# A change to a kernel

A Trainium2 kernel in raw Bass. Each change is traced through the code before it is run; then its result is given, and at the end why.

## The inputs

From the reference program:

~~~python
D_MODEL = 1024
BATCH = 1
SEQ = 512
DEPTH = 1
N_MIXERS = 2
N_META = 16
FOX_HEADS = 16
FOX_HEAD_DIM = D_MODEL // FOX_HEADS
FOX_Q_BLOCK = 128
HGRN_EXPAND = 128
HGRN_HEADS = D_MODEL // HGRN_EXPAND
HGRN_DK = HGRN_EXPAND
HGRN_DV = D_MODEL // HGRN_HEADS
HGRN_CHUNK = 64
FFN_HIDDEN = -(-8 * D_MODEL // (3 * 256)) * 256
N_FOX = (DEPTH + N_MIXERS - 1) // N_MIXERS
N_HGRN = DEPTH // N_MIXERS
EPS = 1e-6
CHUNK = 64
D_CONV = D_MODEL
CONV_K = 31
SSM_EXPAND = 2
D_INNER = SSM_EXPAND * D_MODEL
SSM_HEADDIM = 64
SSM_HEADS = D_INNER // SSM_HEADDIM
SSM_GROUPS = 4
SSM_HPG = SSM_HEADS // SSM_GROUPS
SSM_STATE = 128
SSM_CONV_K = 4
N_BRANCHES = 2
IN_GLU = 2 * D_CONV
IN_Z = D_INNER
IN_XBC = D_INNER + 2 * SSM_GROUPS * SSM_STATE
IN_DT = SSM_HEADS
IN_GATE = N_BRANCHES * D_MODEL
D_IN_PROJ = IN_GLU + IN_Z + IN_XBC + IN_DT + IN_GATE
MOE_GROUPS = 8
MOE_EXPERTS_PER_GROUP = 8
N_EXPERTS = MOE_GROUPS * MOE_EXPERTS_PER_GROUP
MOE_TOP_K = 2
D_FF_EXPERT = D_MODEL // 2
def setup_inputs(seed=0):
    out = dict(first_inputs(seed))
    for name, value in second_inputs(seed + 1).items():
        if name != "x":
            out[name + "_2"] = value
    return out
def setup_inputs(seed=0):
    import zlib
    import numpy as np
    out = dict(_drawn_inputs(seed))
    spreads = {}
    factors = {'attn_norm': 6.557,
     'ffn_norm': 3.544,
     'fox_q_norm': 8.0,
     'fox_k_norm': 8.0,
     'b_ada_2': 2.958,
     'norm1_g_2': 7.913,
     'cv_dw_b_2': 8.0,
     'cv_ln_g_2': 8.0,
     'cv_ln_b_2': 8.0,
     'ssm_conv_b_2': 8.0,
     'd_skip_2': 168.803,
     'ssm_norm_g_2': 8.0,
     'norm2_g_2': 6.317,
     'b_grp_2': 8.0,
     'b_er_2': 8.0,
     'final_g_2': 23.86}
    for name, (base, spread) in spreads.items():
        noise = np.random.default_rng([zlib.crc32(name.encode()), seed]).standard_normal(out[name].shape)
        drawn = base * np.exp(spread * noise) if base else spread * noise
        out[name] = jnp.asarray(drawn.astype(out[name].dtype))
    for name, factor in factors.items():
        out[name] = (out[name] * factor).astype(out[name].dtype)
    return out
~~~

## The kernel

This version passes the check below. Parts that the changes do not touch are left out, as marked.

~~~python
from collections import namedtuple
from contextlib import ExitStack
import numpy as np
import concourse.bass as bass
from concourse import mybir
F32 = mybir.dt.float32
U32 = mybir.dt.uint32
I32 = mybir.dt.int32
F32R = mybir.dt.float32r
ALU = mybir.AluOpType
ACT = mybir.ActivationFunctionType
AX = mybir.AxisListType.X
# ... lines 13 to 23 left out
CONST_COLS = [("ident", 128), ("ones", 128), ("bones", 128), ("ustrict", 128), ("cmask", 128), ("smask", 128),
# ... lines 25 to 35 left out
CO, CN = offsets(CONST_COLS)
PO, PN = offsets(PARAM_COLS)
# ... lines 38 to 57 left out
        self.ps, self.full, self.free = ps, full, free
# ... lines 59 to 72 left out
        self.engine, self.seen = engine, {}
# ... lines 74 to 142 left out
    ps.before = list(ps.count)
# ... lines 144 to 149 left out
    ps.turn = 0
# ... lines 151 to 250 left out
def weight_table(a, RG, RR, wf, wdt, sem):
# ... lines 252 to 341 left out
    for t, (_, raw) in enumerate(grans):
        _, nk, n = raw.shape
# ... lines 344 to 347 left out
def granule_uses(ps, gr_used):
# ... lines 349 to 358 left out
    for c in range(2):
        for _ in range(3):
# ... lines 361 to 365 left out
    for half, (k0, nk) in enumerate(HALVES):
# ... lines 367 to 369 left out
        for c in range(2):
            for _ in range(4):
# ... lines 372 to 385 left out
    for c in range(2):
        for _ in range(4):
# ... lines 388 to 393 left out
def build_program(nc, a):
    with ExitStack() as ctx:
# ... lines 396 to 400 left out
        for name, off, n in [(f"r{off}", off, n) for off, n in PARTS_AT] + [("ring_r", 32768 + 2 * WC, 2 * WC)]:
            with ExitStack() as under:
                if off:
                    under.enter_context(nc.sbuf_tensor("before_" + name, [128, off], F32))
# ... lines 405 to 407 left out
        CS = ctx.enter_context(nc.sbuf_tensor("consts_sb", [128, CN], F32))
# ... lines 409 to 411 left out
        PS = ctx.enter_context(nc.psum_tensor("ps", [128, 8, 512], F32))
        RR = parts["ring_r"]
        PSF = PS[:, :, :].rearrange("p a b -> p (a b)")
        ps = Banks(PS, full, free)
        bank_table(ps)
        def C(name, r0=0, r1=128):
            at, n = CO[name]
            return CS[r0:r1, at:at + n]
# ... lines 420 to 422 left out
        def pc(name, k):
            at, _ = PO[name]
# ... lines 425 to 434 left out
        ident, ones, bones = C("ident"), C("ones"), C("bones")
# ... lines 436 to 439 left out
        last_gran = {ld: t for t, (ld, _) in enumerate(grans)}
# ... lines 441 to 534 left out
        def released(i):
# ... lines 536 to 544 left out
            n = [n for n, (ld, _) in ada_load.items() if ld == i][0]
# ... lines 546 to 554 left out
        before9 = [[ld.value for ld in loads if ld.slot is s] for _, s in ring9]
# ... lines 556 to 570 left out
        XH = [Split(hidH, hidL, lambda k, k0=k0: (sem["hid_lo"], k0 + k + 1)) for k0, _ in HALVES]
# ... lines 572 to 578 left out
        def pe(e):
# ... lines 580 to 614 left out
            def sum_rows(name, nk, segs, *keys):
                for k in range(nk):
                    sum_row(name, k, nk, segs, TMP[k % 2], [ps(*key) for key in keys], ones)
# ... lines 618 to 636 left out
                for k in range(8):
                    g = 32 * (k % 4)
                    m = e.matmul(u.ap[g:g + 32], hnm[:, k, :], raw[:, k, :], start=k < 4, stop=k >= 4)
                m.then_inc(u.full, 1)
            def head_norm(stage, j):
                i = norm_at(stage, j)[0]
                if i is not None:
                    w.wait_ge(sem["nsq"], i + 1)
                    for seg, (s0, n) in enumerate(SEGL if i < 8 else SEGT):
                        u = ps("nm", i, seg)
                        w.wait_ge(u.free, u.n)
                        e.matmul(u.ap[:, :n], bones, TMP[i % 2][:, s0:s0 + n], start=True, stop=True).then_inc(u.full, 1)
            w.wait_ge(sem["const"], 16)
            sum_rows("x", 8, SEGL, ("x", 0), ("x", 1))
            for c in range(2):
                meta(ps("km", c), c, RG[:, c * WC:(c + 1) * WC].rearrange("p (k n) -> p k n", k=8))
                for nt in range(4 * c, 4 * c + 4):
                    whole("k", nt, X=XN)
                    head_norm("k", nt)
                um, u = ps("km", c), ps("ks", c)
                w.wait_ge(um.free, um.n + 1)
                w.wait_ge(u.free, u.n)
                for j in range(4):
                    m = e.matmul(u.ap[:, 16 * j:16 * j + 16], ADAP[:, j * 128:(j + 1) * 128], C("sel16"), start=True, stop=True)
                m.then_inc(u.full, 1)
                ada(c)
            whole("f", 0, X=Split(hnH, hnL, XN.ready), m=16)
            u = ps("f", 1)
            w.wait_ge(sem["param"], 16)
            w.wait_ge(u.free, u.n)
            for k in range(8):
                m = e.matmul(u.ap[0:16, :NM], wf[:, k, :], hnm[:, k, 0:NM], start=k == 0, stop=k == 7)
            m.then_inc(u.full, 1)
            for c in range(2):
                ld = grans[9 + 4 * c][0]
                meta(ps("vm", c), ld, RG[:, (ld % 2) * WC:(ld % 2 + 1) * WC].rearrange("p (k n) -> p k n", k=8))
                for kk in range(4):
                    _, wh, wl = granule()
                    for tt in range(4):
                        u = ps("v", c, tt)
                        sl = slice(tt * 128, (tt + 1) * 128)
                        if kk == 0:
                            w.wait_ge(u.free, u.n)
                        for k in range(2):
                            kx = 2 * kk + k
                            e.matmul(u.ap, hnH[:, kx, sl], wh[:, k, :], start=kx == 0, stop=False)
                            e.matmul(u.ap, hnL[:, kx, sl], wh[:, k, :], start=False, stop=False)
                            m = e.matmul(u.ap, hnH[:, kx, sl], wl[:, k, :], start=False, stop=kx == 7)
                        if kk == 3:
                            m.then_inc(u.full, 1)
                        elif tt == 3:
                            m.then_inc(sem["gr_used"], 1)
                    head_norm("v", 4 * c + kk)
                um, u = ps("vm", c), ps("vs", c)
                w.wait_ge(um.free, um.n + 1)
                w.wait_ge(u.free, u.n)
                e.matmul(u.ap[0:16], C("sel16"), ADAP, start=True, stop=True).then_inc(u.full, 1)
                ada(2 + c)
            for nt in range(8):
                whole("q", nt, X=XN)
                head_norm("q", nt)
                if nt % 4 == 3:
                    ada(4 + nt // 4)
            for nt in range(8):
                whole("g", nt, X=XN)
                if nt < 2:
                    head_norm("g", nt)
                if nt == 1:
                    ada(6)
            def scores(m):
                i, qt = divmod(m, 4)
                ln = NM + 128 * (qt + 1)
                n = min(ln, 512)
                w.wait_ge(sem["sdone"], m)
                w.wait_ge(sem["nrm"], 8 + i + 1)
                for hh in range(2):
                    r = slice(64 * hh, 64 * hh + 64)
                    ins = e.matmul(PS[:, 2 * hh, 0:n], qT[r, i, qt * 128:(qt + 1) * 128], kT[r, i, 0:n], start=True, stop=True)
                if ln > 512:
                    for hh in range(2):
# ... lines 717 to 722 stand in the diff
                w.wait_ge(u.free, u.n)
                for hh in range(2):
                    for j in range(m % 4 + 1):
                        ins = e.transpose(PS[:, 4 + hh, j * 128:(j + 1) * 128], PB[m % 3][hh][:, NM + 128 * j:NM + 128 * (j + 1)], ident)
                ins.then_inc(u.full, 1)
                u = ps("tm", m)
                w.wait_ge(u.free, u.n)
                for hh in range(2):
                    ins = e.transpose(u.ap[0:NM, hh * 128:(hh + 1) * 128], PB[m % 3][hh][:, 0:NM], ident)
                ins.then_inc(u.full, 1)
            def values(m):
                i, qt = divmod(m, 4)
                u = ps("o", i)
                if qt == 0:
                    w.wait_ge(u.free, u.n)
                for ut in (ps("t", m), ps("tm", m)):
                    w.wait_ge(ut.free, ut.n + 1)
                if m == 0:
                    w.wait_ge(ps("vs", 1).free, ps("vs", 1).n + 1)
                    for tt in range(4):
                        w.wait_ge(ps("v", 1, tt).free, ps("v", 1, tt).n + 1)
                for j in range(-1, qt + 1):
                    for hh in range(2):
                        h = 2 * i + hh
                        out = u.ap[64 * hh:64 * hh + 64, qt * 128:(qt + 1) * 128]
                        if j < 0:
                            ins = e.matmul(out, vm[:, 64 * h:64 * h + 64], PTM[m % 2][:, hh, :], start=True, stop=False)
                        else:
                            ins = e.matmul(out, v[:, j, 64 * h:64 * h + 64], PT[m % 2][:, hh, j * 128:(j + 1) * 128], start=False, stop=j == qt)
                ins.then_inc(pv_done(m)[0], 1)
            for b in range(8):
                w.wait_ge(free[b], ps.before[b])
# ... lines 755 to 760 stand in the diff
                    values(m - 3)
            for nt in range(8):
                whole("op", nt, X=XO)
                if nt % 4 == 3:
                    ada(7 + nt // 4)
            sum_rows("fn", 8, SEGT, ("fn",))
            for half, (k0, nk) in enumerate(HALVES):
                for nt in range(k0, k0 + nk):
                    whole("hg", nt, X=XF)
                    whole("hu", nt, X=XF)
                    if nt in (1, 3, 5):
                        ada(9 + nt // 2)
                for c in range(2):
                    for r in (0, 8):
                        for j in range(4):
                            u = ps("fo", half, 4 * c + j)
                            tile(u.ap, XH[half], u, k0=r, first=r == 0, last=r == 8)
            sum_rows("fin", 8, SEGT, ("fin",))
            sum_rows("n1", 8, SEGT, ("n1",))
            def conv_sum(k):
                u = ps("red")
                w.wait_ge(sem["cv"], k + 1)
                if k == 0:
                    w.wait_ge(u.free, u.n)
                m = e.matmul(u.ap, ones, cv[:, k, :], start=k == 0, stop=k == 7)
                if k == 7:
                    m.then_inc(u.full, 1)
            for q in range(4):
                for key in conv_tiles(q):
                    whole(*key, X=X1)
                if q == 0:
                    whole("dt", X=X1, m=32)
                if q == 1:
                    ud, u = ps("dt"), ps("dtt")
                    w.wait_ge(ud.free, ud.n + 1)
                    w.wait_ge(u.free, u.n)
                    for c in range(4):
                        m = e.transpose(u.ap[:, c * 32:c * 32 + 32], dtT[:, c * 128:(c + 1) * 128], C("ident", 0, 32)[:, 0:32])
                    m.then_inc(u.full, 1)
            for tt in range(4):
                u = ps("bt", tt)
                w.wait_ge(u.free, u.n)
                w.wait_ge(sem["bc"], 4)
                for g in range(4):
                    m = e.transpose(u.ap[:, g * 128:(g + 1) * 128], Bf[:, g, tt * 128:(tt + 1) * 128], ident)
                m.then_inc(u.full, 1)
            for k in range(4):
                conv_sum(k)
            whole("eg", 0, X=X1)
            conv_sum(4)
            conv_sum(5)
            u = ps("acc")
            w.wait_ge(sem["acs"], 1)
            w.wait_ge(u.free, u.n)
            for c in range(4):
                m = e.transpose(u.ap[0:32, c * 128:(c + 1) * 128], TK[:, 0, c * 32:(c + 1) * 32], ident)
            m.then_inc(u.full, 1)
            whole("eg", 1, X=X1)
            u = ps("sb")
            w.wait_ge(sem["acs"], 5)
            w.wait_ge(u.free, u.n)
            for c in range(4):
                m = e.transpose(u.ap[:, c * 32:c * 32 + 32], acsT[:, c * 128:(c + 1) * 128], C("ident", 0, 32)[:, 0:32])
            m.then_inc(u.full, 1)
            whole("eg", 2, X=X1)
            ub, u = ps("sb"), ps("sc")
            w.wait_ge(ub.free, ub.n + 1)
            w.wait_ge(u.free, u.n)
            e.matmul(u.ap[:, 0:128], ident[:, 127:128].broadcast_to([128, 128]), TK[:, 1, :], start=True, stop=True).then_inc(u.full, 1)
            conv_sum(6)
            conv_sum(7)
            whole("eg", 3, X=X1)
            sum_rows("ln", 8, SEGT, ("ln",))
            whole("eg", 4, X=X1)
            whole("eg", 5, X=X1)
            for nt in range(8):
                whole("co", nt, X=XC)
            def pair_b(g, i):
                p = 4 * g + i
                u = ps("yo", p)
# ... lines 841 to 857 left out
            def group_sum(g):
                u = ps("gn", g)
                for k in range(4):
                    sum_row(("gn", g), k, 4, SEGT, TMP[k % 2], [u], ones)
# ... lines 862 to 937 left out
            e.matmul(u.ap[:, 0:256], ones, PRE[:, 0:4, :].rearrange("p a b -> p (a b)"), start=False, stop=True)
            e.matmul(u.ap[:, 256:320], ones, PRE[:, 4, :], start=True, stop=True).then_inc(u.full, 1)
# ... lines 940 to 1005 left out
            def block(at, done):
                loop_wait(e, osem["gather"], done * 16)
                for k in range(8):
                    m = e.transpose(PS[:, 0, k * BLK:(k + 1) * BLK], OXG[:, k * 128:(k + 1) * 128], C("ident", 0, BLK)[:, 0:BLK])
# ... lines 1010 to 1012 left out
                for k in range(8):
                    e.matmul(PS[0:64, 1, :], OXT[:, k, :], cols(EW[0], 8)[:, k, :], start=k == 0, stop=k == 7)
                    m = e.matmul(PS[64:128, 1, :], OXT[:, k, :], cols(EW[1], 8)[:, k, :], start=k == 0, stop=k == 7)
                m.then_inc(osem["h"], 1)
                loop_wait(e, osem["hc"], done)
                for j in range(4):
                    m = e.transpose(PS[:, 2, j * 128:(j + 1) * 128], H13[0][:, j * 128:(j + 1) * 128], ident)
                m.then_inc(osem["ht"], 1)
                loop_wait(e, osem["mul"], done)
                for k in range(4):
                    for hh in range(2):
                        m = e.matmul(PS[64 * hh:64 * hh + 64, 3, :], HT[0][:, k, :], cols(EW[2], 4)[:, k, 512 * hh:512 * hh + 512], start=k == 0, stop=k == 3)
# ... lines 1025 to 1040 left out
        def act(e):
# ... lines 1042 to 1092 left out
            e.dma_start(CS[:, :], a["consts"]).then_inc(sem["const"], 16)
# ... lines 1094 to 1146 left out
            for m in range(32 + 3):
# ... lines 1148 to 1153 left out
                if 2 <= m < 34:
# ... lines 1155 to 1159 left out
                    evict(PT[m % 2][:, :, 0:at], u, ACT.Copy, src=PS[:, 4:6, 0:at])
# ... lines 1161 to 1181 left out
            for half, (k0, nk) in enumerate(HALVES):
# ... lines 1183 to 1196 left out
                for _ in range(16):
# ... lines 1198 to 1371 left out
            for c in range(2):
                for _ in range(8):
# ... lines 1374 to 1441 left out
            def block(at, done):
                loop_wait(e, osem["h"], done)
                e.activation(H13[0].rearrange("t (k p) -> t p k", k=4), PS[:, 1, :].rearrange("t (p k) -> t p k", k=4), ACT.Copy).then_inc(osem["hc"], 1)
                loop_wait(e, osem["ht"], done)
                e.activation(SL[0], cols(PS[:, 2, :], 4)[:, :, 0:64], ACT.Silu).then_inc(osem["silu"], 1)
# ... lines 1447 to 1461 left out
        def dve(e):
# ... lines 1463 to 1535 left out
            e.tensor_tensor_scan(cT, C("ones", 0, 16)[:, 0:1].broadcast_to([16, L]), FL[:, 1, :], 0.0, ALU.mult, ALU.subtract).then_inc(sem["cscan"], 1)
# ... lines 1537 to 1566 left out
                        ins.then_inc(sem["sdone"] if hh else d.next(), 1)
# ... lines 1568 to 1572 left out
                    w.wait_ge(sem["sdone"], m + 1)
# ... lines 1574 to 1697 left out
            for c in range(4):
                sl = slice(c * 128, (c + 1) * 128)
                e.tensor_tensor_scan(DT[:, 2, sl], C("ones", 0, 32), DT[:, 1, sl], 0.0, ALU.mult, ALU.add).then_inc(sem["acs"], 1)
# ... lines 1701 to 1922 left out
            e.tensor_tensor_scan(INC, ones[:, 0:64], NB, 0.0, ALU.mult, ALU.add).then_inc(d.next(), 1)
# ... lines 1924 to 1997 left out
            def block(at, done):
                loop_wait(e, osem["xt"], done)
                e.tensor_copy(OXT, cols(PS[:, 0, :], 8)).then_inc(osem["xtc"], 1)
                loop_wait(e, osem["silu"], done)
                e.tensor_tensor(HT[0], SL[0], cols(PS[:, 2, :], 4)[:, :, 64:128], ALU.mult).then_inc(osem["mul"], 1)
                loop_wait(e, osem["y"], done)
                e.tensor_tensor(YO[0], PS[:, 3, :], G2, ALU.mult).then_inc(osem["yc"], 1)
# ... lines 2005 to 2023 left out
        def pool(e):
# ... lines 2025 to 2032 left out
            def tiles(n):
                for _ in range(n):
# ... lines 2035 to 2041 left out
            for name in ("tok_d", "row0_d", "row1_d"):
                e.dma_start(a[name].rearrange("(p n) o -> p (n o)", p=128), ones[:, 0:OVER * BLK // 128].bitcast(U32)).then_inc(sem["ol"], 16)
# ... lines 2044 to 2137 left out
        def sp(e):
# ... lines 2139 to 2173 left out
                            w.wait_ge(sem["sdone"], 4 * (p - 1))
# ... lines 2175 to 2179 left out
            for i, (what, ex) in enumerate(use_order):
                ap, s, _ = matrix(what, ex)
# ... lines 2182 to 2230 left out
def shape_constants():
# ... lines 2232 to 2237 left out
    put("ones", 1.0)
# ... lines 2239 to 2309 left out
~~~

## The check

Each version is built for the chip and then run in the instruction-level simulator with its race detector on. The run must end, and the outputs must be finite and agree with the reference within bounds. A version can fail by a data race, a semaphore race, a deadlock, NaN or inf, wrong values, a read of memory that it has not written, or a refusal by the build. The simulator fills memory that was never written with NaN and refuses most reads of bytes that still belong to an earlier tile.

## Change 1, to the kernel above

~~~diff
--- before.py
+++ after.py
@@ -717,6 +717,9 @@
                         r = slice(64 * hh, 64 * hh + 64)
                         ins = e.matmul(PS[:, 2 * hh + 1, 0:ln - 512], qT[r, i, qt * 128:(qt + 1) * 128], kT[r, i, 512:ln], start=True, stop=True)
                 ins.then_inc(sem["qk"], 1)
+            def filler(out, n):
+                for _ in range(n):
+                    e.matmul(out, ones, CS[:, 0:256], start=True, stop=True)
             def transposes(m):
                 u = ps("t", m)
                 w.wait_ge(sem["pnorm"], 2 * m + 2)
@@ -755,6 +758,7 @@
             for m in range(32 + 3):
                 if m < 32:
                     scores(m)
+                    filler(PS[:, 3, 256:512], 2)
                 if 2 <= m < 34:
                     transposes(m - 2)
                 if m >= 3:
~~~

### Trace

1. The diff has two hunks. Hunk one defines `filler(out, n)` inside the PE program: `n` matmuls with stationary `ones` and moving `CS[:, 0:256]`, `start=True, stop=True`, with no wait and no increment. Hunk two calls `filler(PS[:, 3, 256:512], 2)` after `scores(m)` for m = 0..31. It touches PSUM bank 3, columns 256 to 511, all 128 partitions.

2. Operands. `CS` is `[128, CN]` in F32. `CONST_COLS` begins with `("ident", 128), ("ones", 128)`, so columns 0:256 are those two constants. The output has 256 fp32 columns, 1024 bytes, inside one bank. Stationary is 128 by 128. The shapes agree, and TensorE writes only PSUM, as it must.

3. Are the constants loaded? The ACT queue has `e.dma_start(CS[:, :], a["consts"]).then_inc(sem["const"], 16)`, and PE does `w.wait_ge(sem["const"], 16)` before its first `sum_rows`. The filler comes much later on PE, so that wait closes the read.

4. Is bank 3 still owned by an earlier stage at m = 0? Before the loop stands `for b in range(8): w.wait_ge(free[b], ps.before[b])`, which includes bank 3. The earlier owner is closed by that loop.

5. What does the loop keep in bank 3? `scores` writes `PS[:, 2 * hh, 0:n]`, banks 0 and 2, and for ln > 512 it writes `PS[:, 2 * hh + 1, 0:ln - 512]`, banks 1 and 3. With `ln = NM + 128 * (qt + 1)` and NM = 16, qt = 0, 1, 2, 3 gives 144, 272, 400, 528. Only qt = 3 uses bank 3, columns 0:16, for hh = 1. Thus m = 3, 7, ..., 31 place live scores there.

6. Does the filler damage those values? Columns 256:512 do not meet 0:16. Its `start=True` clears the bank's written bits, but the score matmul there is already complete as a group (`start=True, stop=True`), and bits are not data. Both are issued on PE, where the Trainium skill's TensorE page states that matmuls complete in program order. Values survive on the PE side.

7. Who reads bank 3, and when? `scores` ends with `ins.then_inc(sem["qk"], 1)`. The softmax lines are mostly left out; the printed VectorE line `ins.then_inc(sem["sdone"] if hh else d.next(), 1)` shows the per-head work ending in `sdone`. PE next checks `w.wait_ge(sem["sdone"], m)` at the head of the following `scores`, guarding the reuse of banks 0 to 3. All 528 columns must be consumed between `qk` and the freeing of those banks, including the 16 in bank 3.

8. What orders the filler against that read? Take m = 0: scores use banks 0 and 2, the filler uses bank 3, no meeting. Take m = 3: PE waits `sdone >= 3`, writes banks 0 and 2, then 1 and 3, and raises `qk` to 4 with the last score matmul. The two filler matmuls follow without a wait. The consumer is released by that same `qk` value and reads bank 3 columns 0:16, while the filler, issued after the increment, writes bank 3. The guard `sdone >= 4` is only reached in `scores(4)`, after the filler. No increment follows the filler that the consumer could have waited on. At m = 31 the same holds, with no further `scores` at all.

9. Does disjointness by column excuse it? The PSUM page of the Trainium skill says two engines on one bank and quadrant at once collide even at disjoint columns, and that guarding goes by bank and quadrant. The filler covers all four quadrants, and the score read covers all query rows. The suspicion stands: an unordered PE write beside another engine's read in bank 3.

10. Other neighbours. `transposes` writes banks 4 and 5 plus its own units; the `op` tiles after the loop follow the last filler on the same PE queue. No semaphore count changes, so no new wait can stall and no increment is duplicated.

11. Weighing: values, constants, shapes and counts hold. The one fault is the bank 3 overlap at qt = 3, first possible at m = 3. A column-only detector could let it by, since the bytes differ, but the bank conflict is unordered on every such trip. The forecast is a data race of the bank-conflict kind.

Verdict before the run: it fails with a data race (chance of passing: 24 in 100).

### Result

The version failed with a data race.

~~~text
PsumBankConflict: PSUM bank conflict (core 0): DVE READ(ps) and the earlier PE WRITE(ps) both use PSUM bank 3, partitions 0-31, and nothing orders them: the earlier instruction is PE instruction #988 and engine DVE is only synchronized with PE instructions through #986.
Prior Instruction I-1890 :  PE Matmult out=[dt.float32@ps_set+1792:[[4096, 128], [1, 256]]] in=[dt.float32@consts_sb_set:[[871, 128], [1, 256]], dt.float32@consts_sb_set+128:[[871, 128], [1, 128]]] start_tensor_calc=True stop_tensor_calc=True tile_size=(128, 128) tile_position=(0, 0) 
Current Instruction I-13080 : DVE TensorTensor out=[dt.float32@scr_set+928:[[1640, 128], [1, 128]]] in=[dt.float32@ps_set+1424:[[4096, 128], [1, 128]], dt.float32@arena_set+27680:[[32768, 128], [1, 128]]] op=AluOpType.add  update:S[sdone]++1
~~~

## Trying a fix

Step 8 found this at m = 3. PE #988 is the second filler, #986 the score matmul carrying `qk`. The DVE add reads from 1424: columns 400:528 of head 1, whose last 16 lie in bank 3. The filler belongs between the `sdone` wait and the scores.

~~~diff
--- before.py
+++ after.py
@@ -710,4 +710,5 @@
                 w.wait_ge(sem["sdone"], m)
                 w.wait_ge(sem["nrm"], 8 + i + 1)
+                filler(PS[:, 3, 256:512], 2)
                 for hh in range(2):
                     r = slice(64 * hh, 64 * hh + 64)
@@ -759,5 +760,4 @@
                 if m < 32:
                     scores(m)
-                    filler(PS[:, 3, 256:512], 2)
                 if 2 <= m < 34:
                     transposes(m - 2)
~~~

The `sdone` wait closes the previous trip's read of bank 3, and the later `qk` increment covers the fillers before the next read. At m = 0 the `free[b]` waits cover them. `filler` is bound before the loop calls `scores`, no count changes, and the scores write bank 3 last. What remains is a left-out reader of banks 0 to 3 that `sdone` does not close, which is unlikely because the scores already rely on it. Chance of passing: 93 in 100.

The patched version passed the check.

The run confirms that the fillers before the scores are ordered with the bank 3 reads; the patched version was not run on a chip. The patch cures the fault and keeps both fillers per trip, but they no longer follow the scores, and the scores now queue behind them. The forecast's "the scores write bank 3 last" holds only for qt = 3. That #986 carries `qk`, that #988 is the second filler and that the trip is m = 3 are likely, not printed; the output offset 1792 shows that #988 is a filler.

## Why change 1 failed

The PSUM page of the Trainium skill sets the rule: a TensorE write and a VectorE read must be ordered by bank and quadrant, even at disjoint columns. Before the change, each trip's `sdone` wait and the `qk` on its last score matmul enclosed every PE write to banks 0 to 3 in the loop.

On a chip the PSUM page gives error 1004 and wrong read data if the accesses overlap in time; whether they would was not run.

The trace in hindsight. The forecast before the change's run was right, and steps 8 and 9 decided it. One sentence of step 8 claims more than the code shows, that no increment follows the filler that the consumer could have waited on: those of `transposes(m - 2)` and `values(m - 3)` follow it on PE in the same trip, and only the message shows that the VectorE read is not ordered behind them.

Steps 7 and 8 took the reader's wait on `qk` from left-out VectorE lines. The message settles that the order is missing, whichever semaphore the reader waits on. It also settles step 11's doubt about a column-only detector, since the check objected although the bytes differ. The patched version passed, so the check found no second fault with the fillers in their new place.

To carry over. When matmuls are added after a semaphore increment that releases another engine to read PSUM, compare banks and quadrants, not columns, and follow a score row past 512 columns into the next bank.
